# A change to a kernel

A Trainium2 kernel in raw Bass. Each change is traced through the code before it is run; then its result is given, and at the end why.

## The inputs

From the reference program:

~~~python
D_MODEL = 1024
BATCH = 1
SEQ = 512
DEPTH = 2
HEAD_DIM = 64
EPS = 1e-6
N_BRANCH = 3
CONV_WIDTH = D_MODEL
CONV_KERNEL = 31
RET_HEADS = 4
RET_QK_DIM = D_MODEL // RET_HEADS
RET_V_DIM = 2 * RET_QK_DIM
RET_CHUNK = 128
RET_THETA = 10000.0
ATTN_HEADS = D_MODEL // HEAD_DIM
ATTN_KV_HEADS = 4
ATTN_WINDOW = 128
ATTN_BLOCK = 128
ROPE_THETA = 500000.0
ROPE_DIM = HEAD_DIM // 4
IN_SPLITS = (
    2 * CONV_WIDTH,
    CONV_WIDTH,
    RET_HEADS * RET_QK_DIM,
    RET_HEADS * RET_QK_DIM,
    RET_HEADS * RET_V_DIM,
    RET_HEADS * RET_V_DIM,
    ATTN_HEADS * HEAD_DIM,
    ATTN_KV_HEADS * HEAD_DIM,
    ATTN_KV_HEADS * HEAD_DIM,
    ATTN_HEADS * HEAD_DIM,
    N_BRANCH * D_MODEL,
)
IN_WIDTH = sum(IN_SPLITS)
DEPTH_2 = 1
CHUNK = 64
GM_BLOCK = 128
GM_GROUP_DIM = 128
GM_WIDTH = D_MODEL
GM_GROUPS = GM_WIDTH // GM_GROUP_DIM
HG_DK = 128
HG_DV = 128
HG_HEADS = D_MODEL // 128
HG_KWIDTH = HG_HEADS * HG_DK
HG_WIDTH = HG_HEADS * HG_DV
HG_CHUNK = 16
def setup_inputs(seed=0):
    out = dict(first_inputs(seed))
    for name, value in second_inputs(seed + 1).items():
        if name != "x":
            out[name + "_2"] = value
    return out
def setup_inputs(seed=0):
    import zlib
    import numpy as np
    out = dict(_drawn_inputs(seed))
    spreads = {}
    factors = {'conv_b': 3.066,
     'conv_ln_g': 5.144,
     'conv_ln_b': 5.909,
     'q_norm_g': 8.0,
     'k_norm_g': 8.0,
     'attn_sink': 8.0}
    for name, (base, spread) in spreads.items():
        noise = np.random.default_rng([zlib.crc32(name.encode()), seed]).standard_normal(out[name].shape)
        drawn = base * np.exp(spread * noise) if base else spread * noise
        out[name] = __import__('jax').numpy.asarray(drawn.astype(out[name].dtype))
    for name, factor in factors.items():
        out[name] = (out[name] * factor).astype(out[name].dtype)
    return out
~~~

## The kernel

This version passes the check below. Parts that the changes do not touch are left out, as marked.

~~~python
import concourse.bass as bass
from concourse import mybir
from contextlib import ExitStack
P = 128
T = 512
PRIMED = 1
D = 1024
NT = D // P
DEPTH = 2
TAPS = 31
PAD = TAPS // 2
PARTNER = [r + 8 if r < 8 else r - 8 if r < 16 else r for r in range(32)]
# ... lines 13 to 48 left out
def build(nc, ins, out, xsave):
    f32, f32r, i16, i32 = mybir.dt.float32, mybir.dt.float32r, mybir.dt.int16, mybir.dt.int32
    A = mybir.ActivationFunctionType
    O = mybir.AluOpType
    AX = mybir.AxisListType.X
    ctx = ExitStack()
    with ctx:
# ... lines 56 to 83 left out
        xp = ctx.enter_context(nc.psum_tensor("xp", [P, 4, T], f32))
# ... lines 85 to 91 left out
        def scores_of(t, hf):
            return gem[:, hf, :] if t % 2 == 0 else (gem[:, 2, :] if hf == 0 else xp[:, 2, :])
# ... lines 94 to 140 left out
        MX, DEN = sm[:, 59:63], sm[:, 63:67]
# ... lines 142 to 176 left out
        vt_done, vt_ready = sem("vt_done"), sem("vt_ready")
# ... lines 178 to 182 left out
        s_done, m_ready, p_exp, r_ready, p_ready0, p_ready1 = (sem(n) for n in (
            "s_done", "m_ready", "p_exp", "r_ready", "p_ready0", "p_ready1"))
# ... lines 185 to 220 left out
        def _(pool):
# ... lines 222 to 235 left out
            def probabilities(L, t):
                c = t % 3
                pool.wait_ge(r_ready, L * 16 + t // 3 * 2 + c)
                for hf in range(2):
                    last = pool.tensor_scalar(PB[c][hf], PB[c][hf], REC[c][:, hf:hf + 1], None, O.mult)
# ... lines 241 to 274 left out
        def _(pe):
# ... lines 276 to 338 left out
            def layer(L):
# ... lines 340 to 499 left out
                def qk(t):
# ... lines 501 to 507 left out
                    elif t == 1:
                        pe.wait_ge(evac[2], u + 1 + PRIMED)
                        pe.wait_ge(vt_ready, L * 2 + 2)
# ... lines 511 to 513 left out
                    for n, cols in spans(c):
                        lo, hi = max(n - 1, 0), min(n + 2, 4)
                        for q, key, first, last in ((qh, kh, True, False), (ql, kh, False, False), (qh, kl, False, True)):
                            for hf in range(2):
                                d = slice(hf * 64, hf * 64 + 64)
                                mm = pe.matmul(scores_of(t, hf)[:, cols], q[d, n * P:(n + 1) * P],
                                               key[d, lo * P:hi * P], start=first, stop=last)
                    mm.then_inc(s_done, 1)
                def turn_p(t):
# ... lines 523 to 529 left out
                    for hf in range(2):
                        if t:
                            pe.wait_ge(t_ready, L * 48 + (t - 1) * 2 + hf + 1)
                        for b in range(4 if c == 0 else 3):
                            cols = slice(b * P, (b + 1) * P)
                            mm = pe.transpose(xp[:, hf, cols], PB[c][hf][:, cols], ident[:, :])
                        mm.then_inc(t_done, 1)
                def a_pv(p):
# ... lines 538 to 541 left out
                    for c in range(3):
                        for n, cols in spans(c):
                            lo, hi = max(n - 1, 0), min(n + 2, 4)
                            for j in range(lo, hi):
                                at = cols.start + (j - lo) * P
                                for hf in range(2):
                                    d = slice(hf * 64, hf * 64 + 64)
                                    mm = pe.matmul(xp[d, 3, n * P:(n + 1) * P],
                                                   VTA[:, j, pr * P + hf * 64:pr * P + hf * 64 + 64],
                                                   PT[c][hf][:, at:at + P], start=(j == lo), stop=(j == hi - 1))
# ... lines 552 to 773 left out
        def _(act):
# ... lines 775 to 842 left out
            def layer(L):
# ... lines 844 to 984 left out
                for v in range(2):
                    act.wait_ge(vt_done, L * 2 + v + 1)
                    act.activation(VTA[:, :, v * P:(v + 1) * P],
                                   xp[:, 2 + v, :].rearrange("p (a b) -> p a b", a=4), A.Copy)\
                        .then_inc(vt_ready, 1)
# ... lines 990 to 1020 left out
                def turned_p(t):
# ... lines 1022 to 1024 left out
                    for hf in range(2):
                        act.wait_ge(t_done, L * 48 + t * 2 + hf + 1)
                        act.activation(PT[t % 3][hf][:, 0:w], xp[:, hf, 0:w], A.Copy).then_inc(t_ready, 1)
                def exps(t):
# ... lines 1029 to 1031 left out
                    for hf in range(2):
                        for b, (n, cols) in enumerate(spans(c)):
                            x = hf * k + b
                            root = t // 3 * 8 + 2 * n + hf
                            act.activation(PB[c][hf][:, cols], scores_of(t, hf)[:, cols], A.Exp, bias=NM[i][:, x:x + 1],
                                           scale=rsq[:, root:root + 1], accum_out=RSUM[i][:, x:x + 1])
                    for hf in range(2):
                        head, x = C_SINK + t // 12 * 8 + t // 3 % 4 + 4 * hf, slice(hf * k, hf * k + k)
# ... lines 1040 to 1332 left out
        def _(dve):
# ... lines 1334 to 1428 left out
            def layer(L):
# ... lines 1430 to 1625 left out
                    rope_products(G + 1, 1, 0)
                    rope_low(hd + 1, 0)
                    rope_products(G + 1, 1, 1)
                    rope_sums()
                    gate_products((2, 3))
                    rope_low(hd + 1, 1)
                    gated(hd)
                    value_means(hd + 1)
                    add_out(G + 3, u + 3)
                    dve.drain()
                G, u = g0 + RET3[0], u0 + RET3[1]
                decay_arg(3)
                mask_scores(3)
                conv(EARLY + 3, 0, HEAD_CUT)
                sum_squares(3)
                gate_products(range(4))
                conv(EARLY + 3, HEAD_CUT, TAPS)
                gated(3)
                def key_low(n):
                    dve.wait_ge(a_sq, L * 10 + n + 1)
                    tt(zlo[:, 4 + n, :], RT[0], zhi[:, 4 + n, :].bitcast(f32), O.subtract).then_inc(a_low, 1)
                key_low(0)
                early_rest()
                def a_normed(n):
                    x = NORMED[n]
                    dve.wait_ge(a_rs, L * 10 + n + 1)
                    stt(x, x, vec[:, C_KG:C_KG + 1], RS, O.mult, O.mult).then_inc(a_kn, 1)
                def turn_step(n, step):
                    x = NORMED[n]
                    dve.drain()
                    if step == 0:
                        if n < 2:
                            tt(RT[1], x, tab[:, 0, :], O.mult)
                        else:
                            dve.wait_ge(a_sq, L * 10 + n + 1)
                            stt(RT[1], x, vec[:, C_QG:C_QG + 1], tab[:, 0, :], O.mult, O.mult)
                    elif step == 1:
                        dve.stream_shuffle(RT[2], x, PARTNER)
                    elif step == 2:
                        if n < 2:
                            tt(RT[2], RT[2], tab[:, 1, :], O.mult)
                        else:
                            stt(RT[2], RT[2], vec[:, C_QP:C_QP + 1], tab[:, 1, :], O.mult, O.mult)
                    else:
                        tt(x, RT[1], RT[2], O.add).then_inc(a_rope, 1)
                def a_rotated(n):
                    for step in range(4):
                        turn_step(n, step)
                dve.wait_ge(tab_in, L * 32 + 32)
                apart(dve)
                for n in range(2):
                    a_normed(n)
                    if n == 0:
                        key_low(1)
                    a_rotated(n)
                def keys_low(pr):
                    kh, kl = key_parts(L, pr)
                    dve.wait_ge(k_high, L * 2 + pr + 1)
                    tt(kl, KA[:, pr, :], kh.bitcast(f32), O.subtract).then_inc(k_ready, 1)
                def queries_low(p):
                    qh, ql = query_parts(L, p)
                    dve.wait_ge(x_high, L * 8 + p + 1)
                    tt(ql, QR[p], qh.bitcast(f32), O.subtract).then_inc(x_ready, 1)
                for k in range(4):
                    a_rotated(k + 2)
                    add_out(G + 3, u + 3, (k,))
                    if k == 1:
                        keys_low(0)
                        keys_low(1)
                    elif k > 1:
                        queries_low(k - 2)
                ts(NSK, vec[:, C_SINK:C_SINK + 16], -1.0, None, O.mult)
                u = u0 + ATT[1]
                a_rotated(6)
                queries_low(2)
                a_rotated(7)
                def per_head(tile, p, k):
                    at = p // 4 * 8 + p % 4
                    return tile[:, at:at + 5:4][:, :, None].to_broadcast([P, 2, k])
                def maxes(t):
# ... lines 1706 to 1721 stand in the diff
                    dve.drain()
                    stt(nm, mx, -1.0, per_head(NSK, p, k), O.mult, O.min).then_inc(m_ready, 1)
                def normalise(t):
                    c, i = t % 3, t % 2
                    w = 2 * len(BLOCK_SETS[c])
                    dve.wait_ge(p_exp, L * 24 + (t + 1))
                    tt(DEN[:, 0:w], RSUM[i][:, 0:w], ES[i][:, 0:w], O.add)
                    dve.drain()
                    rec = dve.reciprocal(REC[c][:, 0:w], DEN[:, 0:w])
                    if c:
                        rec.then_inc(r_ready, 1)
                        return
                    dve.drain()
                    for hf in range(2):
                        for b, (n, cols) in enumerate(spans(0)):
                            x = PB[0][hf][:, cols]
                            last = ts(x, x, REC[0][:, hf * 2 + b:hf * 2 + b + 1], None, O.mult)
                    last.then_inc(p_ready0, 1)
                def gate(p):
                    dve.wait_ge(th_ready, L * 8 + (p + 1))
                    stt(SG[:, p % 2, :], TH, 1.0, gem[:, 3, :], O.add, O.mult).then_inc(evac[3], 1)
                def gated_head(p):
                    dve.wait_ge(ao_done, L * 8 + (p + 1))
                    dve.drain()
                    stt(ZT, xp[:, 3, :], 0.5, SG[:, p % 2, :], O.mult, O.mult).then_inc(ao_read, 1)
                def head_split(p):
                    split(zhi[:, p, :], zlo[:, p, :], ZT, z_ready)
                maxes(0)
                a_rotated(8)
                normalise(0)
                maxes(1)
                dve.drain()
                for t in range(2, 24):
                    p, c = t // 3, t % 3
                    maxes(t)
                    normalise(t - 1)
                    if c == 2:
                        gate(p)
                    if c == 0 and p >= 2:
                        gated_head(p - 2)
                    if t in (3, 6, 9, 12, 15):
                        queries_low(p + 2)
                    if c == 2 and p >= 2:
                        head_split(p - 2)
                    if t in (4, 7, 10, 13):
                        turn_step(9, t // 3 - 1)
                normalise(23)
                gated_head(6)
                dve.drain()
                head_split(6)
                gated_head(7)
                dve.drain()
                head_split(7)
                dve.drain()
                y = [cv[:, i, PAD:PAD + T] for i in range(NT)]
                def sum8(get, acc):
                    tt(acc, get(0), get(1), O.add)
                    for i in range(2, NT):
                        dve.drain()
                        last = tt(acc, acc, get(i), O.add)
                    return last
                G, u = g0 + ATT_OUT[0], u0 + ATT_OUT[1]
                sum8(lambda i: y[i], TT[:, 0, :])
                dve.drain()
                split(*SUMS, TT[:, 0, :], csum)
                def merge_first(it):
                    for k in (2, 3):
                        product(G + it, k)
                        dve.wait_ge(evac[k - 2], u + it + 1 + PRIMED)
                        tt(MG[:, it * 2 + (k - 2), :], gem[:, k, :], SG[:, k - 2, :], O.mult)\
                            .then_inc(evac[k], 1)
                merge_first(0)
                merge_first(1)
                dve.wait_ge(cmean, L + 1)
                for i in range(NT):
                    stt(y[i], xp[:, 0, :], -1.0 / D, y[i], O.mult, O.add)
                dve.drain()
                tt(TT[:, 0, :], y[0], y[0], O.mult)
                for i in range(1, NT):
                    tt(TT[:, 1 + i % 2, :], y[i], y[i], O.mult)
# ... lines 1802 to 2217 left out
~~~

## The check

Each version is built for the chip and then run in the instruction-level simulator with its race detector on. The run must end, and the outputs must be finite and agree with the reference within bounds. A version can fail by a data race, a semaphore race, a deadlock, NaN or inf, wrong values, a read of memory that it has not written, or a refusal by the build. The simulator fills memory that was never written with NaN and refuses most reads of bytes that still belong to an earlier tile.

## Change 1, to the kernel above

~~~diff
--- before.py
+++ after.py
@@ -1706,16 +1706,19 @@
                     p, c, i = t // 3, t % 3, t % 2
                     k = len(BLOCK_SETS[c])
                     dve.wait_ge(s_done, L * 24 + (t + 1))
+                    if t == 0:
+                        dve.wait_ge(vt_ready, L * 2 + 2)
+                    peaks = scores_of(t + (c == 0), 1)[:, 3 * P:4 * P]
                     for hf in range(2):
                         for b, (n, cols) in enumerate(spans(c)):
                             lo = P if n == 0 else 0
                             apart(dve)
                             x = scores_of(t, hf)[:, cols]
                             dve.tensor_tensor_reduce(x, x, amask[:, lo:lo + width(n)], 1.0, -3e38,
-                                                     O.add, O.max, MX[:, hf * k + b:hf * k + b + 1])
+                                                     O.add, O.max, peaks[:, hf * k + b:hf * k + b + 1])
                     dve.drain()
                     nm = NM[i][:, 0:2 * k].rearrange("p (h b) -> p h b", h=2)
-                    mx = MX[:, 0:2 * k].rearrange("p (h b) -> p h b", h=2)
+                    mx = peaks[:, 0:2 * k].rearrange("p (h b) -> p h b", h=2)
                     roots = rsq[:, p * 8:p * 8 + 8].rearrange("p (n h) -> p h n", h=2)
                     dve.wait_ge(a_rs, L * 10 + 3 + p)
                     tt(mx, mx, roots[:, :, 0:4:3] if c == 0 else roots[:, :, c:c + 1], O.mult)
~~~

### Trace

1. The hunk changes `maxes(t)` only.
   - At t == 0 a wait on `vt_ready` for L*2+2 is added on VectorE.
   - `peaks` is a 128-column PSUM view, columns 384:512 of `scores_of(t + (c == 0), 1)`. The banks it can name are gem 1 and xp 2.
   - The reduce's accumulator output moves from `MX` (SBUF) to `peaks`.
   - `mx`, read and rewritten by `tt` and read by `stt`, moves the same way.

2. Which columns do scores occupy? The mask lines give n = 0 and 3 two blocks each and n = 1 and 2 three each, since `lo, hi = max(n - 1, 0), min(n + 2, 4)`. `normalise` treats c == 0 as the two-block set, with `hf * 2 + b`. So c = 0 fills 4 × 128 = 512 columns and c = 1, 2 fill 384. For c != 0, columns 384:512 of the tile's own hf = 1 bank are spare. For c == 0 they are not, which is why the other parity's bank is borrowed: tile t+1 has c = 1 and leaves 384:512 unused.

3. Operand legality. The reduce reads x in PSUM and `amask`, used as SBUF, and writes x. Its accumulator is an fp32 column in PSUM, and VectorE may write 4-byte elements there. `tt` reads `mx` from PSUM with `roots`, an rsq view used as an activation scale; `stt` reads `mx` with NSK, a view in the small per-head storage. Neither takes a second score tensor from PSUM. At most 4 columns of `peaks` are used, and each is written before `mx` reads it, after `dve.drain()`. No unwritten read appears.

4. First trip, t = 0: `peaks` = xp[:, 2, 384:512]. ScalarE reads that bank in `act.activation(VTA[...], xp[:, 2 + v, :]...)`. Could the accumulators overwrite values not yet copied? The new `vt_ready` wait to L*2+2 covers both increments of the layer, so that use is closed. PE's t == 1 branch waits for the same value, so the count is attainable. No printed increment of it depends on `m_ready`, so a new cycle is not visible.

5. Still t = 0, what does PE do? `qk(0)` ends with `s_done`, and `qk(1)` writes `scores_of(1, 1)` = xp[:, 2, 0:384]. Its printed waits are `evac[2]` and `vt_ready`; neither reports that VectorE has finished `maxes(0)`. VectorE writes and reads xp bank 2, columns 384:388, after the same `vt_ready` value. Bytes are disjoint, but bank and all four quadrants are the same. The Trainium skill's PSUM page states that TensorE writes and VectorE reads or writes in one bank × quadrant collide even at disjoint columns. Lines 511 to 513 are left out, so a further wait there cannot be checked.

6. Does another engine meet the same bank later? Take t = 3: c = 0, so `peaks` = `scores_of(4, 1)` = gem[:, 1, 384:512]. Tile 2 is also even, and ScalarE's `exps(2)` reads gem[:, 1, 0:384] through `scores_of(t, hf)[:, cols]`. VectorE's order is `maxes(2)`, `normalise(1)`, `gate(0)`, `maxes(3)`. `normalise(1)` waits for `p_exp` L*24+2, hence tile 1 only. `maxes(3)` waits for `s_done` L*24+4 and later `a_rs`. The wait for tile 2's exponentials comes in `normalise(2)`, after `maxes(3)`. `s_done` for tile 3 concerns the odd banks, last used by tile 1, and need not imply tile 2's exponentials. So the printed waits leave a ScalarE read and VectorE accesses in gem bank 1 unordered.

7. Middle and last trips: t = 6 borrows xp 2, used by tile 5 before and tile 7 after; t = 21 borrows xp 2, used by 20's odd neighbours.

8. Correction to step 7: tile 20 is even; `scores_of(22, 1)` is gem 1, shared with tiles 20 and 22. For t = 21 the ScalarE neighbour is tile 20 and the PE neighbour is `qk(22)`. Tile 23 has c = 2 and keeps its peaks in its own xp 2 bank, alongside its own scores, where `exps(23)` follows `m_ready`.

9. Could `qk`'s start flag destroy the peaks? `start=first` clears written bits and not data, and the matmuls of `qk(t + 1)`, after a tile with c == 0, write columns below 384. Values are not lost that way; the trouble is the shared bank.

10. Weighing: the VTA overwrite is closed by the new wait, and operands and columns fit. The fault met first is at t = 0, `qk(1)` against VectorE in xp bank 2, and it recurs with `exps(t - 1)` whenever c == 0. Old `MX` was in SBUF and had no such neighbour. The remaining doubt is the omitted waits. The forecast is a PSUM bank conflict reported as a data race.

Verdict before the run: it fails with a data race (chance of passing: 20 in 100).

### Result

The version failed with a data race.

~~~text
PsumBankConflict: PSUM bank conflict (core 0): PE WRITE(xp) and the earlier DVE READ(xp) both use PSUM bank 6, partitions 0-31, and nothing orders them: the earlier instruction is DVE instruction #583 and engine PE is only synchronized with DVE instructions through #562.
Prior Instruction I-15735 : DVE TensorScalarPtr out=[dt.float32@sm_set+67:[[112, 128], [1, 4]]] in=[dt.float32@xp_set+1408:[[2048, 128], [1, 4]], -1, dt.float32@sm_set+8:[[112, 128], [4, 2], [0, 2]]] op0=AluOpType.mult reverse0=False op1=AluOpType.min reverse1=False apply_transpose=False is_tensor_scalar_addr=False is_scalar_tensor_tensor=True is_tensor_tensor_scan=False negate_second_output=False  update:S[m_ready]++1
Current Instruction I-2311 :  PE Matmult out=[dt.float32@xp_set+1024:[[2048, 128], [1, 384]]] in=[dt.float32r@zhi_set+265216:[[4096, 64], [1, 384]], dt.float32r@zhi_set+264320:[[4096, 64], [1, 128]]] start_tensor_calc=True stop_tensor_calc=False tile_size=(64, 128) tile_position=(64, 0) 
~~~

## Trying a fix

Step 5 found it: DVE's `stt` read of the peaks at t = 0 (#583, beyond PE's #562) meets `qk(1)` in xp, bank 6. Step 6 holds for gem. Every c == 0 tile borrows a bank; its own two are full, so only those peaks return to `MX`.

~~~diff
--- before.py
+++ after.py
@@ -1709,5 +1709,5 @@
                     if t == 0:
                         dve.wait_ge(vt_ready, L * 2 + 2)
-                    peaks = scores_of(t + (c == 0), 1)[:, 3 * P:4 * P]
+                    peaks = MX if c == 0 else scores_of(t, 1)[:, 3 * P:4 * P]
                     for hf in range(2):
                         for b, (n, cols) in enumerate(spans(c)):
~~~

Tiles with c == 0 need four columns, which `MX` holds, and leave the neighbour's bank alone. The other sixteen per layer keep their peaks in PSUM, in the bank of their own scores, which `exps(t)` reads after `m_ready`; PE's reuse of it likely follows `p_exp`. The `vt_ready` wait stays, harmless, since the failing run got past it. The remaining risk is a left-out reuse of a score bank that does not wait for those exponentials. Chance of passing: 91 in 100.

The patched version passed the check.

The pass confirms that ending the borrowing cures the fault (not run on a chip). It gives up PSUM peaks for eight of 24 tiles per layer. No run tested "Step 6 holds for gem". That PE's reuse follows `p_exp` was a guess at left-out lines. The leftover `vt_ready` wait could go, since t = 0 no longer touches `xp`.

## Why change 1 failed

The deciding rule comes from the message and from the Trainium skill's PSUM page: TensorE writes and VectorE reads in one bank and quadrant must be ordered, even at disjoint columns. On a chip a collision gives error 1004 and possibly wrong data, and only where the two accesses overlap in time (not run). Before the change, `MX` in SBUF kept the peaks of every tile out of all PSUM banks.

The trace in hindsight. Step 5 decided it. Step 7 is false: "t = 21 borrows xp 2"; `scores_of(22, 1)` is gem 1, as step 8 corrects. Step 10's "recurs with `exps(t - 1)` whenever c == 0" fails at t = 0, where no tile -1 exists.

Step 5 left open a wait in the omitted lines 511 to 513; the message settles that nothing ordered the pair it names. The suspected second fault, `exps(2)` against `maxes(3)` in gem bank 1, is shown by no run. Step 6 passed over the wait on `th_ready` in `gate(0)`, whose increment is not printed and which might order the two. The patched version does not have that pair in gem bank 1, because c == 0 tiles use `MX`.

To carry over. When scratch moves from SBUF into spare columns of a PSUM bank, check every other engine that uses that bank in the same quadrants, before or after, and whether something orders its accesses with those to the scratch. A wait on the bank's earlier user does not cover the later one.
